# A change to a kernel

A Trainium2 kernel in Tile. Each change is traced through the code before it is run; then its result is given, and at the end why.

## The inputs

From the reference program:

~~~python
D_MODEL = 1024
BATCH = 1
SEQ = 256
DEPTH = 1
CHUNK = 64
Q_BLOCK = 128
HEAD_DIM = 64
N_HEADS_SB = 8
N_HEADS_FOX = 8
D_SB = N_HEADS_SB * HEAD_DIM
D_FOX = N_HEADS_FOX * HEAD_DIM
N_BRANCH = 2
IN_SIZES = (D_SB, D_SB, D_SB, D_SB,
            D_FOX, D_FOX, D_FOX, D_FOX,
            N_HEADS_FOX,
            N_BRANCH * D_MODEL)
D_IN = sum(IN_SIZES)
EPS = 1e-6
NEG_BIG = -1e30
D_MIX = D_MODEL
D_ATTN = D_MIX // 2
D_CONV = D_MIX - D_ATTN
N_HEADS = D_ATTN // HEAD_DIM
N_KV = 2
HPG = N_HEADS // N_KV
KV_DIM = N_KV * HEAD_DIM
N_MIX_GROUPS = D_MIX // HEAD_DIM
CONV_WIDTH = 3
CMP_LEN = 32
CMP_STRIDE = 16
CMP_HIDDEN = 256
SLC_LEN = 64
N_SELECT = 16
WINDOW = 512
N_BUCKETS = 32
MAX_DISTANCE = 128
N_GROUPS = 8
EXPERTS_PER_GROUP = 8
N_EXPERTS = N_GROUPS * EXPERTS_PER_GROUP
TOP_K = 2
D_EXPERT = D_MODEL // 2
MOE_BLOCK = 128
FORCED_SCORE = 1e4
N_IN = D_ATTN + 6 * KV_DIM + 3 * N_HEADS + 3 * D_CONV
_drawn_inputs = setup_inputs
def setup_inputs(seed=0):
    out = dict(first_inputs(seed))
    for name, value in second_inputs(seed + 1).items():
        if name != "x":
            out[name + "_2"] = value
    return out
def setup_inputs(seed=0):
    import zlib
    import numpy as np
    out = dict(_drawn_inputs(seed))
    spreads = {}
    factors = {'b_ada': 2.997,
     'norm_g': 5.418,
     'b_gate': 8.0,
     'b_ada_2': 3.965,
     'norm1_w_2': 5.784,
     'q_norm_w_2': 8.0,
     'k_norm_w_2': 8.0,
     'cmp_pos_k_2': 8.0,
     'cmp_pos_v_2': 3.098,
     'out_norm_w_2': 7.397,
     'norm2_w_2': 7.453,
     'b_group_2': 8.0,
     'b_expert_2': 8.0}
    for name, (base, spread) in spreads.items():
        noise = np.random.default_rng([zlib.crc32(name.encode()), seed]).standard_normal(out[name].shape)
        drawn = base * np.exp(spread * noise) if base else spread * noise
        out[name] = jnp.asarray(drawn.astype(out[name].dtype))
    for name, factor in factors.items():
        out[name] = (out[name] * factor).astype(out[name].dtype)
    return out
~~~

## The kernel

This version passes the check below. Parts that the changes do not touch are left out, as marked.

~~~python
import math
from collections import deque
from contextlib import ExitStack
import numpy as np
import concourse.bass as bass
import concourse.tile as tile
from concourse import mybir
from concourse.bass import ds
from concourse._compat import with_exitstack
F32 = mybir.dt.float32
F32R = mybir.dt.float32r
I32 = mybir.dt.int32
AF = mybir.ActivationFunctionType
OP = mybir.AluOpType
# ... lines 15 to 17 left out
P = 128
D = 1024
S = 256
KC = 8
# ... lines 22 to 25 left out
WBUFS = 3
# ... lines 27 to 71 left out
):
    nc = tc.nc
    V, A, T, G = nc.vector, nc.scalar, nc.tensor, nc.gpsimd
    A.preload_act_table_set("natural_log_exp_and_others")
    def pool(name, bufs=1, side="left", space=None):
# ... lines 77 to 79 left out
        return tc.tile_pool(name=name, bufs=bufs, reuse_waits="tile", **kw)
# ... lines 81 to 83 left out
    def add_slots(name, n, at=0):
        slots[at:at] = [ctx.enter_context(pool(name, n))] * n
# ... lines 86 to 91 left out
    def take():
        slot = slots.pop(0)
        slots.append(slot)
        return slot.tile([P, 4096], F32, tag="w", name="wt")
# ... lines 96 to 109 left out
    def va(name, i=0, n=None):
        o, w = OFF_A[name]
        return sa[:, o + i:o + (w if n is None else i + n)]
    def vb(name, i=0, n=None):
        o, w = OFF_B[name]
        return sb[:, o + i:o + (w if n is None else i + n)]
# ... lines 116 to 118 left out
    ident, negtri, before, bones, m3, msb = (vc(n) for n in ("ident", "negtri", "before", "bones", "m3", "msb"))
# ... lines 120 to 127 left out
    V.tensor_reduce(out=fold, in_=ident.rearrange("p (j n) -> p n j", n=32), axis=AX.X, op=OP.add)
    e8 = cp.tile([P, KC], F32, name="ce")
    A.activation(e8, va("c2"), AF.Exp, scale=-1.0)
    V.tensor_scalar(e8, e8, 1.0, None, op0=OP.add)
    V.reciprocal(e8, e8)
    sc2 = cp.tile([P, KC], F32, name="sc2")
# ... lines 134 to 139 left out
    V.tensor_reduce(out=pick1, in_=ident[:, 0:P:32], axis=AX.X, op=OP.add)
    modc = cp.tile([P, 24], F32, name="modc")
    mod2c = cp.tile([P, 40], F32, name="mod2c")
# ... lines 143 to 145 left out
        A.activation(dst, tmp, AF.Exp, scale=-0.5)
    def row_rstd(src, junk, pool_):
        st = pool_.tile([P, 3], F32, name="rowst", bufs=2)
        A.activation(junk, src, AF.Square, accum_out=st[:, 0:1])
# ... lines 150 to 152 left out
    def mm_tile(name):
        return ps.tile([P, 512], F32, tag=mm_tag[0], name=name, bufs=mm_tag[1])
    todo, ready, after = deque(), deque(), []
    held = [0]
    def add(prep, run, takes=False, dense=False):
        todo.append((prep, run, takes, dense))
    def prepare(most=9):
        while todo and most:
            most -= 1
            prep, run, takes, dense = todo[0]
            if takes and held[0] >= len(slots) or dense and sum(r[2] for r in ready) >= WBUFS - 1:
                break
            todo.popleft()
            held[0] += takes
            ready.append((run, prep(), dense))
    def feed(n=2):
        while n > 0:
            if not ready:
                prepare()
            if not ready:
                break
            run, arg, dense = ready.popleft()
            prepare()
            nxt = run(arg)
            if dense:
                settle()
            if nxt is not None:
                wait, f = nxt if isinstance(nxt, tuple) else (1, nxt)
                after.append([wait, f])
            n -= dense
    def settle(now=False):
        late = after[:]
        after.clear()
        for entry in late:
            entry[0] -= 1
            if entry[0] > 0 and not now:
                after.append(entry)
                continue
            nxt = entry[1]()
            if nxt is not None:
                after.append([1, nxt])
# ... lines 194 to 197 left out
    def finish():
        while after:
            settle(True)
    def product(src, kind, h, evict, h0=0, parts=(0, 1), tag=None):
        c = 4 * len(parts)
        cols = src.shape[-1] // c // S
        st = {"left": cols * len(parts)}
        def fetch(i=0, n=1):
            if "t" not in st:
                st["t"] = take()[:, :src.shape[-1]]
            w = src.shape[-1] // n
            nc.sync.dma_start(st["t"][:, w * i:w * i + w], src[:, w * i:w * i + w])
            return st["t"]
        def prep(s, part):
            st["left"] -= 1
            if not st["left"]:
                held[0] -= 1
            hi = fr.tile([P, 4, S], F32R, tag="wh", name="wh", bufs=WBUFS)
            lo = fr.tile([P, 4, S], F32R, tag="wl", name="wl", bufs=WBUFS)
            wt = st["t"].rearrange("p (c f) -> p c f", c=c)
            split(hi, lo, wt[:, 4 * part:4 * part + 4, S * s:S * s + S])
            return hi, lo
        def run(s, part, w):
            first, last = part == parts[0], part == parts[-1]
            if first:
                st[s] = mm_tile("mm" + kind) if tag is None else ps.tile([P, 512], F32, tag=tag[0], name="mm" + kind, bufs=tag[1])
            for i in range(2):
                pt = st[s][:, S * i:S * i + S]
                for k in range(4):
                    hs = [u[:, h0 + 4 * part + k, :] for u in h]
                    ws = [u[:, k, :] for u in w]
                    lhs, rhs = (ws, hs) if kind == "T" else (hs, ws)
                    mm3(pt, [u[:, P * i:P * i + P] for u in lhs], rhs, first and i == k == 0, last and k == 3, i == 1)
            if last:
                return evict(s, st[s])
        return cols, fetch, prep, run
    def dense(src, kind, h, evict, h0=0, parts=(0, 1), pieces=1, across=False):
        cols, fetch, prep, run = product(src, kind, h, evict, h0, parts)
        keys = [(s, part) for s in range(cols) for part in parts]
        if across:
            keys = [(s, part) for part in parts for s in range(cols)]
        def get(n, key):
            if n == 0:
                for i in range(pieces):
                    fetch(i, pieces)
            return prep(*key)
        for n, key in enumerate(keys):
            add(lambda n=n, key=key: get(n, key), lambda w, key=key: run(*key, w), takes=(n == 0), dense=True)
    def gemv(src, cz, done, pieces=1):
        def run(wt):
            pt = mm_tile("gv")
            for r in range(2):
                for j in range(4):
                    T.matmul(pt[32 * j:32 * j + 32], cz[:, j + 4 * r, :], wt[:, j + 4 * r, :],
                             start=(r == 0), stop=(r == 1))
            row = fr.tile([P, 512], F32, tag="acc", name="gvrow", bufs=2)
            A.copy(row, pt)
            held[0] -= 1
            return lambda: done(row)
        add(lambda: load8(src, pieces), run, takes=True)
    def gemv_v(src, cv, done):
        def run(wt):
            acc = fr.tile([P, 512], F32, tag="acc", name="acc", bufs=2)
            V.tensor_scalar(acc, wt[:, 0, :], cv[:, 0:1], None, op0=OP.mult)
            for k in range(1, KC):
                V.scalar_tensor_tensor(acc, wt[:, k, :], cv[:, k:k + 1], acc, op0=OP.mult, op1=OP.add)
            held[0] -= 1
            return LAG, lambda: done(acc)
        add(lambda: load8(src), run, takes=True)
    def gemv_t(src, cb, dst, bias, pieces=1):
        def run(wt):
            for m in range(4):
                V.tensor_tensor_reduce(out=wt[:, m], in0=wt[:, m], in1=cb, scale=1.0, scalar=0.0,
                                       op0=OP.mult, op1=OP.add, accum_out=dst[:, m:m + 1])
            held[0] -= 1
            V.tensor_add(dst, dst, bias)
# ... lines 274 to 293 left out
    def mod2(n, pe=False):
        if n < TURNED:
            gemv_t(w_ada2[n], c2b, mod2c[:, 4 * n:4 * n + 4], vb("b_ada2", 4 * n, 4))
        elif pe:
            gemv(w_ada2[n], cz2, g2_cols(n - 10))
        else:
            gemv_v(w_ada2[n], sc2, g2_cols(n - 10))
    def split(hi, lo, src):
        A.copy(hi, src)
        V.tensor_sub(lo, src, hi.bitcast(F32))
    def mm3(pt, lhs, rhs, first, last, skip):
        (lh, ll), (rh, rl) = lhs, rhs
        T.matmul(pt, lh, rh, start=first, stop=False, skip_group_check=skip)
        T.matmul(pt, lh, rl, start=False, stop=False, skip_group_check=skip)
        T.matmul(pt, ll, rh, start=False, stop=last, skip_group_check=skip)
    def transposed(h, src_fn, gain, shift, chunks=range(KC), tags=("mm", "mm")):
        pts = []
        for n, c in enumerate(chunks[::2]):
            pt = mm_tile("tp") if tags[n % 2] == "mm" else ps.tile([P, 512], F32, tag="pv", name="tp", bufs=1)
            for i in range(2):
                for a in range(2):
                    T.transpose(pt[:, S * i + P * a:S * i + P * a + P], src_fn(a, c + i), ident)
            pts.append((c, pt))
        def rest():
            ts = []
            for n, (c, pt) in enumerate(pts):
                t = wk.tile([P, 512], F32, tag="t512", name="hTt")
                for i in range(2):
                    half = slice(S * i, S * i + S)
                    g, b = gain[:, c + i:c + i + 1], shift[:, c + i:c + i + 1]
                    if n % 2:
                        V.tensor_scalar(t[:, half], pt[:, half], g, b, op0=OP.mult, op1=OP.add)
                    else:
                        A.activation(t[:, half], pt[:, half], AF.Identity, scale=g, bias=b)
                ts.append((c, t))
            for c, t in ts:
                split(h[0][:, c:c + 2, :], h[1][:, c:c + 2, :], t.rearrange("p (c t) -> p c t", c=2))
        return rest
    def sigmoid(dst, x):
        A.activation(dst, x, AF.Exp, scale=-1.0)
        A.activation(dst, dst, AF.Ln, bias=1.0)
        A.activation(dst, dst, AF.Exp, scale=-1.0)
    def sc_tile(name):
        return ps.tile([P, 512], F32, tag="sc", name=name, bufs=4)
    def softmax(zs, biases, factor):
        mx = wk.tile([P, 2, 2], F32, name="sc_m")
        sm = wk.tile([P, 2, 2], F32, name="sc_l")
        scs = []
        for i, (z, bias) in enumerate(zip(zs, biases)):
            sc = wk.tile([P, 384], F32, tag="w0", name="sc_s", bufs=4)
# ... lines 344 to 348 left out
            A.activation(sc[:, 256:384], sc[:, 256:384], AF.Exp, bias=mx[:, i, 0:1], scale=-1.0,
                         accum_out=sm[:, i, 0:1])
# ... lines 351 to 356 left out
        for i, sc in enumerate(scs):
# ... lines 358 to 362 left out
        for sc in scs:
# ... lines 364 to 372 left out
    def pv_pair(pv, v, ws, cols, start=True, stop=True):
        for w, hs, c in zip(ws, halves, cols):
            T.matmul(pv[hs, 0:256], v[:, 0, c], w[:, 0:256], start=start, stop=False)
        for w, hs, c in zip(ws, halves, cols):
# ... lines 377 to 379 left out
    fr = main.enter_context(pool("fr", side="right"))
    c2b = fr.tile([P, D], F32, name="c2b")
    gain3 = cp.tile([P, KC], F32, name="gain3")
    shift3, g1c = mod2c[:, 16:24], mod2c[:, 32:40]
    lgb = cp.tile([P, 72], F32, name="lgb")
# ... lines 385 to 389 left out
    wr = vb("wr").rearrange("p (j n) -> p j n", j=KC)
    yh = [fr.tile([P, KC, S], F32R, tag="y" + n, name="y" + n) for n in "hl"]
    with ExitStack() as b1:
        p1 = b1.enter_context(pool("p1"))
        wk = b1.enter_context(pool("wk1", 2))
        def everywhere(dst, cols):
            for i in range(2):
                pt = mm_tile("everywhere")
                for k in range(4):
                    T.matmul(pt[:, P * k:P * k + P], cols[:, 4 * i + k:4 * i + k + 1].to_broadcast([P, P]), ident,
                             start=True, stop=True)
                A.copy(dst[:, 512 * i:512 * i + 512], pt)
        gain = p1.tile([P, KC], F32, name="gain")
        hT = [fr.tile([P, KC, S], F32R, tag="h" + n, name="h" + n) for n in "hl"]
        gates = []
        def scaled(dst, scale):
            def evict(s, pt):
                A.activation(dst[:, 2 * s:2 * s + 2, :], pt.rearrange("p (a t) -> p a t", a=2), AF.Copy, scale=scale)
            return evict
        def natural(dst):
            def evict(s, pt):
                A.copy(dst[:, :, S * s:S * s + S], pt.rearrange("p (a n) -> p a n", a=2))
            return evict
        def proj_z(src, dst):
            def evict(s, pt):
                if not dst:
                    dst.append(p1.tile([P, 4, S], F32, tag="z", name="z"))
# ... lines 417 to 421 left out
        def proj_g(src, n0):
            def evict(s, pt):
                if not gates:
                    gates.append(p1.tile([P, 16, S], F32, tag="gates", name="gates"))
# ... lines 426 to 437 left out
        def sb_scores(q, k, hp):
            zs = [sc_tile("zsb") for _ in range(2)]
            for z, hs in zip(zs, halves):
                T.matmul(z[:, 0:256], k[hs, hp, 0:P], q[hs, hp, :], start=True, stop=True)
            for z, hs in zip(zs, halves):
                T.matmul(z[:, 256:384], k[hs, hp, P:S], q[hs, hp, P:S], start=False, stop=True,
                         skip_group_check=True)
            es = []
            for z in zs:
                e = wk.tile([P, 384], F32, tag="w0", name="sbe", bufs=4)
                A.activation(e, z[:, :384], AF.Abs)
                A.activation(e, e, AF.Exp, scale=-1.0)
# ... lines 450 to 454 left out
                es.append(e)
            return zs, es
        def sb_weights(zs, es):
            ws = []
            for z, e in zip(zs, es):
# ... lines 460 to 462 left out
                w = wk.tile([P, 384], F32, tag="w1", name="sbw", bufs=3)
                V.scalar_tensor_tensor(w, z[:, :384], 0.0, msb, op0=OP.min, op1=OP.add)
                A.activation(w, w, AF.Exp)
                ws.append(w)
            return ws
        def fox_scores(q, k, F, hp):
            zs = [sc_tile("zfx") for _ in range(2)]
            sel = [pick[:, 2 * hp + h:2 * hp + h + 1].to_broadcast([P, P]) for h in range(2)]
            for z, hs in zip(zs, halves):
                T.matmul(z[:, 0:256], q[hs, hp, P:S], k[hs, hp, :], start=True, stop=True)
            for z, hs in zip(zs, halves):
                T.matmul(z[:, 256:384], q[hs, hp, 0:P], k[hs, hp, 0:P], start=False, stop=True,
# ... lines 475 to 480 left out
        def gate(n):
            gemv_t(w_ada[4 + n], cb, modc[:, 16 + 4 * n:20 + 4 * n], va("b_ada", 16 + 4 * n, 4))
        mg, hx, acc = [], [], []
        gatec = modc[:, 16:24]
        stats = p1.tile([P, 6, 2], F32, name="stats")
        def proj_o(br):
            def evict(s, pt):
                n0 = 2 * s
                gs = gates[0][:, 8 * br + n0:8 * br + n0 + 2, :]
                V.tensor_mul(gs, pt.rearrange("p (a t) -> p a t", a=2), gs)
                if br:
                    if not mg:
                        mg.extend(fr.tile([P, KC, S], F32R, tag="h" + n, name="m" + n) for n in "hl")
                    g0 = gates[0][:, n0:n0 + 2, :]
                    V.tensor_add(g0, g0, gs)
                    split(mg[0][:, n0:n0 + 2, :], mg[1][:, n0:n0 + 2, :], g0)
            dense(w_o[br], "T", yh, evict, 4 * br, (0,))
        def out1(j):
            def evict(s, pt):
                if not hx:
                    hx.extend(fr.tile([P, KC, S], F32R, tag="y" + n, name="hx" + n) for n in "hl")
                    acc.append(ps.tile([P, 512], F32, tag="pv", name="sums", bufs=1))
                n = 2 * j + s
                for i in range(2):
                    c = 2 * n + i
                    V.scalar_tensor_tensor(xT[:, c], pt[:, S * i:S * i + S], gatec[:, c:c + 1], xT[:, c],
                                           op0=OP.mult, op1=OP.add)
                    A.activation(hx[0][:, c, :], xT[:, c], AF.Copy, scale=gain2[:, c:c + 1])
                sq = wk.tile([P, 512], F32, tag="t512", name="sq")
                A.activation(sq, xT[:, 2 * n:2 * n + 2, :].rearrange("p c t -> p (c t)"), AF.Square)
                def rest():
                    for i in range(2):
                        c = 2 * n + i
                        V.scalar_tensor_tensor(hx[1][:, c, :], xT[:, c], gain2[:, c:c + 1],
                                               hx[0][:, c, :].bitcast(F32), op0=OP.mult, op1=OP.subtract)
                    for q in range(4):
                        i, k = divmod(q, 2)
                        w = final2[:, 2 * n + i:2 * n + i + 1] if k else col[:, 0:1]
                        T.matmul(acc[0][32 * q:32 * q + 32, :S], w.to_broadcast([P, 32]), sq[:, S * i:S * i + S],
                                 start=(n == 0), stop=(n == 3))
                return rest
            dense(w_out[j], "T", mg, evict)
        start = b1.enter_context(ExitStack())
# ... lines 524 to 557 stand in the diff
        for c in range(0, KC, 2):
            pt = sc_tile("px")
            for i in range(2):
# ... lines 561 to 600 stand in the diff
        proj_g(w_in[8], 0)
        gate(0)
        proj_g(w_in[9], 4)
        gate(1)
        mod2(2)
        dense(w_in[4], "T", hT, lambda s, pt: scaled(later[0], -0.125)(s, pt))
        mod2(3)
        dense(w_in[5], "T", hT, lambda s, pt: scaled(later[1], 1.0)(s, pt))
        dense(w_in[6], "N", hT, lambda s, pt: natural(later[2])(s, pt))
        mod2(4)
        proj_z(w_in[7], zb)
        mod2(5)
        proj_o(0)
        proj_g(w_in[10], 8)
        mod2(6)
        proj_g(w_in[11], 12)
        mod2(7)
        nc.sync.dma_start(cs[:, P:], consts[:, P:])
        nc.sync.dma_start(sb, small_b)
        for q in range(4):
# ... lines 621 to 627 stand in the diff
        pick = p1.tile([P, 8], F32R, name="pick")
        for f in Fc:
            V.tensor_scalar(f, m3, 0.0, None, op0=OP.mult)
        V.tensor_copy(pick, ident[:, 0:8])
        wf = sa[:, f0:f0 + 256].rearrange("p (c n) -> p c n", n=32)
        frow = quads(mm_tile("ft"), lambda i: wf[:, i // 2], lambda i: hT[i % 2][:, i // 2, :].bitcast(F32), 16)
        feed()
        ft = mm_tile("ftT")
# ... lines 636 to 638 left out
        A.activation(fa, ft[0:8, :S], AF.Abs, bias=va("bf")[0:8])
        A.activation(fa, fa, AF.Exp, scale=-1.0)
        A.activation(fa, fa, AF.Ln, bias=1.0)
        V.tensor_scalar(fb, ft[0:8, :S], va("bf")[0:8], -1.0, op0=OP.add, op1=OP.mult)
        V.scalar_tensor_tensor(fb, fb, 0.0, fa, op0=OP.max, op1=OP.add)
        V.memset(fa, 1.0)
        V.tensor_tensor_scan(out=fa, data0=fa, data1=fb, initial=0.0, op0=OP.mult, op1=OP.subtract)
        V.tensor_copy(Fc[0][0:8], fa)
        V.tensor_sub(Fc[1][0:8], fa, Fc[0][0:8].bitcast(F32))
        feed()
        for hp in range(4):
            ws = sb_weights(*nxt)
            if hp < 3:
                nxt = sb_scores(qa, ka, hp + 1)
            feed()
            pv = ps.tile([P, 512], F32, tag="pv", name="pvs", bufs=1)
            pv_pair(pv, va_, ws, vcols(hp))
            y_out(pv, za[0][:, hp, :], 0, hp)
        later.extend(qkv())
        feed(4)
        oh = wk.tile([33, 384], F32, tag="w1", name="oh", bufs=3)
        nc.gpsimd.dma_start(oh, buckets)
        feed()
        pt = mm_tile("bv")
        T.matmul(pt[0:8, :384], vb("rel")[0:33], oh, start=True, stop=True)
        bvec = wk.tile([8, 384], F32, tag="t512", name="bvec")
        V.tensor_scalar(bvec, pt[0:8, :384], -1.0, None, op0=OP.mult)
        scr = dram.tile([8, P, 384], F32, name="scr")
        nc.gpsimd.dma_start(scr, bvec[:, None, :].to_broadcast([8, P, 384]))
        feed()
        qb, kb, vb_ = later
        scs = fox_scores(qb, kb, Fc, 0)
        feed(4)
        for hp in range(4):
            nxt = fox_scores(qb, kb, Fc, hp + 1) if hp < 3 else None
            pTs = turned(scs)
            feed(2 if hp else 4)
            pv = ps.tile([P, 512], F32, tag="pv", name="pvf", bufs=1)
            pv_pair(pv, vb_, pTs, vcols(hp))
            y_out(pv, zb[0][:, hp, :], 1, hp)
            scs = nxt
        V.scalar_tensor_tensor(gain2, mod2c[:, 8:16], 1.0, vb("norm1"), op0=OP.add, op1=OP.mult)
        V.tensor_mul(gain2, gain2, va("final"))
        final2 = p1.tile([P, KC], F32, name="final2")
        V.tensor_mul(final2, va("final"), va("final"))
        first2 = product(w_in2[0], "N", hx, lambda s, pt: nat(s, pt))
        shacc = []
        def shift_in(t):
            shacc.append(fr.tile([P, 512], F32, tag="acc", name="acc", bufs=2))
            wt = t.rearrange("p (c f) -> p c f", c=KC)
            V.tensor_scalar(shacc[0], wt[:, 0, :], mod2c[:, 0:1], None, op0=OP.mult)
            for k in range(1, KC):
                V.scalar_tensor_tensor(shacc[0], wt[:, k, :], mod2c[:, k:k + 1], shacc[0], op0=OP.mult, op1=OP.add)
        proj_o(1)
        out1(0)
        add(first2[1], shift_in, takes=True)
        out1(1)
        for part in range(2):
            for n in range(2):
                add(lambda n=n, part=part: first2[2](n, part), lambda w, n=n, part=part: first2[3](n, part, w), dense=True)
        while len(todo) + len(ready) > 2:
            feed(1)
        while after:
            settle(True)
        row = wk.tile([P, S], F32, tag="t256", name="sumrow", bufs=2)
        A.copy(row, acc[0][:, :S])
        pt = sc_tile("pss")
# ... lines 706 to 709 left out
        rstd(st[:, 2], st[:, 0], D, st[:, 3])
# ... lines 711 to 714 left out
        hT = [fr.tile([P, KC, S], F32R, tag="h" + n, name="h2" + n) for n in "hl"]
        pr = ps.tile([P, 512], F32, tag="pv", name="pr", bufs=1)
# ... lines 717 to 731 left out
    with ExitStack() as b2:
        p2 = b2.enter_context(pool("p2"))
        wk = b2.enter_context(pool("wk2", 2))
        mx = [fr.tile([P, KC, S], F32R, tag="y" + n, name="x" + n) for n in "hl"]
# ... lines 736 to 742 left out
        def head_rms(dst, src, ws, after=None):
# ... lines 744 to 746 left out
            def rest():
                pq = mm_tile("hr_p")
                T.matmul(pq[:, :n], bones, sq[:, :n], start=True, stop=True)
                r = wk.tile([P, 512], F32, tag="hr", name="hr_r")
                rstd(r[:, :n], pq[:, :n], HD, r[:, :n])
                m = n // len(ws)
                for i, w in enumerate(ws):
                    c = slice(m * i, m * i + m)
                    V.scalar_tensor_tensor(dst[:, c], src[:, c], w, r[:, c], op0=OP.mult, op1=OP.mult)
                if after is not None:
                    return after()
            return rest
        def mix_rms(src, m0, n):
            def parts():
                split(mx[0][:, m0:m0 + n, :], mx[1][:, m0:m0 + n, :], src.rearrange("p (m t) -> p m t", t=S))
            return head_rms(src, src, [vb("outn", m0 + i, 1) for i in range(n)], parts)
        pt = sc_tile("psh")
        T.matmul(pt, ones, shacc[0], start=True, stop=True)
        sW = wk.tile([P, 512], F32, tag="hr", name="sW")
        A.copy(sW, pt)
        def nat(s, pt):
            cols = slice(S * s, S * s + S)
            for a in range(2):
                V.scalar_tensor_tensor(kv[:, a, cols], pt[:, S * a:S * a + S], rr[:, a:a + 1], sW[:, cols],
                                       op0=OP.mult, op1=OP.add)
        def keys(s, pt):
            flat = kT.rearrange("p b t -> p (b t)")
            A.copy(flat, pt)
            return head_rms(flat, flat, [vb("kn", 1, 1), vb("kn", 2, 1)])
# ... lines 776 to 784 left out
        def compress(i):
            def run(wt):
                row = quads(mm_tile("phid"), lambda c: blks[i][:, c], lambda c: wt[:, c], 16)
                held[0] -= 1
                return lambda: rest(row)
            def rest(row):
                ph = mm_tile("phT")
                for m in range(2):
                    T.matmul(ph[:, 32 * m:32 * m + 32], row[:, P * m:P * m + P], fold, start=True, stop=True)
                e = wk.tile([P, 64], F32, name="ehid")
                V.tensor_scalar(e, ph[:, :64], LOW, None, op0=OP.max)
                sigmoid(e, e)
                hid = hids[i]
                V.memset(hid, 0.0)
                for m in range(2):
                    V.tensor_mul(hid[:, m, :, :NCMP],
                                 ph[:, 32 * m:32 * m + 2 * NCMP].rearrange("p (g n) -> p g n", g=2),
                                 e[:, 32 * m:32 * m + 2 * NCMP].rearrange("p (g n) -> p g n", g=2))
            add(lambda: load(w_cmp[i]).rearrange("p (c f) -> p c f", c=16), run, takes=True)
        cu, cy = [], p2.tile([P, 4, S], F32, name="cy")
        def conv(part):
            def evict(s, pt):
                if not cu:
                    cu.append(p2.tile([P, 4, S], F32, tag="cu", name="cu"))
# ... lines 809 to 817 left out
                for m in range(2 * s, 2 * s + 2):
                    u, z = cu[0][:, m], cy[:, m]
                    V.tensor_scalar(z, u, vb("conv", 8 + m, 1), None, op0=OP.mult)
                    V.scalar_tensor_tensor(z[:, 1:S], u[:, 0:S - 1], vb("conv", 4 + m, 1), z[:, 1:S],
                                           op0=OP.mult, op1=OP.add)
                    V.scalar_tensor_tensor(z[:, 2:S], u[:, 0:S - 2], vb("conv", m, 1), z[:, 2:S],
                                           op0=OP.mult, op1=OP.add)
            dense(w_in2[2 + part], "T", hT, evict)
        def out2(j):
            def evict(s, pt):
                n = 2 * j + s
                for i in range(2):
                    c = 2 * n + i
                    V.scalar_tensor_tensor(xT[:, c], pt[:, S * i:S * i + S], g1c[:, c:c + 1], xT[:, c],
                                           op0=OP.mult, op1=OP.add)
# ... lines 833 to 839 stand in the diff
            for i in range(2):
                c = 2 * n + i
                for a in range(2):
                    T.matmul(lgs[a][:, :72], xT[:, c, P * a:P * a + P], wr[:, c], start=(c == 0), stop=(c == KC - 1))
            for i in range(2):
                q = 2 * (n % 2) + i
# ... lines 846 to 862 stand in the diff
                kd = wk.tile([P, 2, 2, HD], F32, tag="w0", name="kd", bufs=4)
# ... lines 864 to 870 stand in the diff
                for a in range(2):
                    T.transpose(pt[:, S * g + P * a:S * g + P * a + P], kds[2 * i + g][:, a], ident)
            pview = pt.rearrange("p (g t) -> p g t", g=2)
            for par in range(2):
                hs = halves[par]
                for g in range(2):
                    base = pview[hs, g, :]
                    src = bass.AP(tensor=base.tensor, offset=base.offset + par,
                                  ap=[base.ap[0], [2, 16], [16, NCMP]])
                    V.tensor_add(blks[i][hs, :, NCMP * g:NCMP * g + NCMP], src,
                                 vb("pos", 16 * i, 16)[hs, :, None].to_broadcast([HD, 16, NCMP]))
        feed(4)
        sg = p2.tile([P, 2, 24], F32, name="sg")
# ... lines 884 to 896 stand in the diff
        o = OFF_B["cw2"][0]
        pk = sc_tile("pkc")
        for g, hs in enumerate(halves):
            for m in range(2):
                T.matmul(pk[hs, 0:16], sb[:, o + HD * m:o + HD * m + HD], hids[0][:, m, g, 0:16],
                         start=(m == 0), stop=(m == 1))
        kcr = p2.tile([P, 16], F32, name="kcr")
        V.tensor_copy(kcr, pk[:, 0:16])
        kc_rest = head_rms(kc, kcr, [vb("kn", 0, 1)])
# ... lines 906 to 912 stand in the diff
        for g in range(2):
            for m in range(2):
                T.matmul(pk[:, HD * g:HD * g + HD], hid4[:, m, g],
                         sb[:, o + HD * m:o + HD * m + HD], start=(m == 0), stop=(m == 1))
        V.tensor_copy(vcm, pk[:, :P].rearrange("p (g d) -> p g d", g=2))
        show("kc", kc)
        def nsa_scores(s):
            hp, br = divmod(s, 2)
            zs = [sc_tile("zn") for _ in range(2)]
            for z, hs in zip(zs, halves):
                T.matmul(z[:, 0:256], qT[hs, hp, P:S], kT[hs, br, :], start=True, stop=True)
            for z, hs in zip(zs, halves):
                T.matmul(z[:, 256:384], qT[hs, hp, 0:P], kT[hs, br, 0:P], start=False, stop=True,
                         skip_group_check=True)
# ... lines 927 to 933 stand in the diff
        for g, hs in enumerate(halves):
            pt = sc_tile("pcs")
            pv4 = pt[:, :128].rearrange("p (h a n) -> p h a n", h=4, a=2)
            for hp in range(4):
                for a in range(2):
                    T.matmul(pv4[:, hp, a, :], qT[hs, hp, P * a:P * a + P], kc[hs, :], start=True, stop=True)
# ... lines 940 to 947 left out
            V.tensor_sub(l8, l8, m8[:, :, None].to_broadcast([P, 8, 16]))
            A.activation(l8, l8, AF.Exp, scale=-1.0)
            for a in range(2):
                V.tensor_scalar(lc[:, :, a, :], lc[:, :, a, :], rk[:, a:a + 1], None, op0=OP.mult)
# ... lines 952 to 955 left out
            sgv = sg[:, :, 12 * g:12 * g + 12].rearrange("p a (h b) -> p h a b", b=3)[:, :, :, 0]
            V.tensor_mul(s4, s4, sgv)
            pp = wk.tile([P, 2, 4, 32], F32, name="cpp")
            V.memset(pp, 0.0)
            for a in range(2):
# ... lines 961 to 967 stand in the diff
                T.transpose(ptt[:, S * g + P * a:S * g + P * a + P], pps[g][:, a], ident)
        A.copy(pcT.rearrange("p g t -> p (g t)"), ptt)
        pv = None
        rest = None
        for s in range(8):
            hp, br = divmod(s, 2)
# ... lines 974 to 980 stand in the diff
                    T.matmul(pv[hs, 0:S], vcm[32 * hp:32 * hp + 32, g, :], pcT[32 * hp:32 * hp + 32, g, :],
                             start=True, stop=False)
            c0 = 256 + P * br
            pv_pair(pv, kv, pTs, [slice(c0 + HD * g, c0 + HD * g + HD) for g in range(2)], False, br == 1)
            if rest is not None:
                rest()
                rest = None
            if br == 1:
# ... lines 989 to 1008 stand in the diff
    pt = mm_tile("pss2")
    for a in range(2):
        T.matmul(pt[:, a:a + 1], row[:, P * a:P * a + P], pick1, start=True, stop=True)
    rstd(r2, pt[:, 0:2], D, rr)
    for a in range(2):
        V.scalar_tensor_tensor(lg[:, a, :], lgs[a][:, :72], r2[:, a:a + 1], lgb, op0=OP.mult, op1=OP.add)
    show("lg", lg)
    main.close()
    add_slots("ring_d", 2, 7)
# ... lines 1018 to 1020 left out
    xp = p3.tile([P, 2, D], F32, name="xp")
    gain, shift = gain3, shift3
# ... lines 1023 to 1030 left out
    for a in range(2):
        A.activation(xp[:, a].rearrange("p (j n) -> p j n", j=4), yacc[:, :, S * a:S * a + S], AF.Copy,
                     scale=r2[:, a:a + 1])
    rev = vc("rev8")[:, None, :].to_broadcast([P, 2, 8])
    def bc(t, n=8):
        return t[:, :, None].to_broadcast([P, 2, n])
# ... lines 1037 to 1040 left out
        V.tensor_reduce(out=m, in_=src, axis=AX.X, op=OP.max)
        V.tensor_tensor(q, src, bc(m), op=OP.is_equal)
        V.tensor_mul(q, q, rev)
        V.tensor_reduce(out=b, in_=q, axis=AX.X, op=OP.max)
        V.tensor_tensor(q, q, bc(b), op=OP.is_equal)
# ... lines 1046 to 1050 left out
    V.tensor_mul(e8, lg[:, :, 8:72].rearrange("p a (g j) -> p a j g", j=8), goh[:, :, None, :].to_broadcast([P, 2, 8, 8]))
    V.tensor_reduce(out=el, in_=e8, axis=AX.X, op=OP.add)
    m1, oh1 = first_max(el, "r1")
    rest = wk.tile([P, 2, 8], F32, name="rest")
    V.scalar_tensor_tensor(rest, oh1, NEG, el, op0=OP.mult, op1=OP.add)
    m2, oh2 = first_max(rest, "r2")
# ... lines 1057 to 1059 left out
    def spread(dst, src):
        V.tensor_mul(dst.rearrange("p a (g j) -> p a g j", j=8), src[:, :, None, :].to_broadcast([P, 2, 8, 8]),
                     goh[:, :, :, None].to_broadcast([P, 2, 8, 8]))
# ... lines 1063 to 1065 left out
    pt = mm_tile("pps")
# ... lines 1067 to 1071 left out
    V.scalar_tensor_tensor(posm, pt[:, 0:2 * NE].rearrange("p (a e) -> p a e", a=2), 1.0, M, op0=OP.add, op1=OP.mult)
# ... lines 1073 to 1077 left out
    V.tensor_reduce(out=wt2[:, 0], in_=gx, axis=AX.X, op=OP.add)
    V.tensor_sub(wt2[:, 1], m2, m1)
    A.activation(wt2[:, 1], wt2[:, 1], AF.Exp)
    V.scalar_tensor_tensor(wt2[:, 2], wt2[:, 1], 1.0, wt2[:, 0], op0=OP.add, op1=OP.mult)
# ... lines 1082 to 1091 left out
    V.tensor_reduce(out=cnt[:, NE:], in_=cnt[:, 0:NE], axis=AX.X, op=OP.max)
    V.tensor_copy(cnti, cnt)
    late = p3.tile([P, 2, NE], F32, name="late")
    V.tensor_scalar(late, posm, float(CAP), None, op0=OP.is_ge)
# ... lines 1096 to 1100 left out
    for e in range(NE):
# ... lines 1102 to 1128 left out
        hs = wk.tile([P, S], F32, name="hs")
# ... lines 1130 to 1134 left out
        pt = ps.tile([P, 512], F32, tag="t", name="ptr")
# ... lines 1136 to 1145 left out
        py = ps.tile([P, S], F32, tag="h", name="py")
# ... lines 1147 to 1237 left out
def _lay_out(i):
# ... lines 1239 to 1248 left out
    w_ada, b_ada = f["w_ada"][0], f["b_ada"][0]
    wa2, ba2 = f["w_ada_2"][0], f["b_ada_2"][0]
    sh1, sc1, g1, sh2, sc2, g2 = (np.arange(D) + D * n for n in range(6))
    order2 = np.concatenate([sh1, sc1, sh2, sc2, g1, g2])
    w_in = f["w_in"][0]
# ... lines 1254 to 1310 left out
~~~

## The check

Each version is built for the chip and then run in the instruction-level simulator with its race detector on. The run must end, and the outputs must be finite and agree with the reference within bounds. A version can fail by a data race, a semaphore race, a deadlock, NaN or inf, wrong values, a read of memory that it has not written, or a refusal by the build. The simulator fills memory that was never written with NaN and refuses most reads of bytes that still belong to an earlier tile. Tile gives a tile its slot at its first write; tiles of one tag take their slots in the order in which the code first writes them, while other ready work may be reordered; a deadlock over slots is found when the kernel is built.

## Change 1, to the kernel above

~~~diff
--- before.py
+++ after.py
@@ -524,34 +524,10 @@
         start.enter_context(tc.manual_schedule(engines={ENG.Activation, ENG.DVE, ENG.PE}))
         cb = p1.tile([P, D], F32, name="cb")
         everywhere(cb, va("c"))
-        everywhere(c2b, sc2)
-        def quarter(n, tiles):
-            for m, t in enumerate(tiles):
-                nc.sync.dma_start(t, w_ada[n][:, D * m:D * m + D])
-            def work(m):
-                o = 4 * n + m
-                V.tensor_tensor_reduce(out=tiles[m], in0=tiles[m], in1=cb, scale=1.0, scalar=0.0,
-                                       op0=OP.mult, op1=OP.add, accum_out=modc[:, o:o + 1])
-                if m == 3:
-                    o = 4 * n
-                    V.tensor_add(modc[:, o:o + 4], modc[:, o:o + 4], va("b_ada", o, 4))
-                    if n > 1:
-                        c = slice(o - 8, o - 4)
-                        V.scalar_tensor_tensor(gain[:, c], modc[:, o:o + 4], 1.0, va("norm_g")[:, c], op0=OP.add, op1=OP.mult)
-            return work
-        def spare_y():
-            ts = [fr.tile([P, 2, D], F32, tag="y" + n, name="wy") for n in "hl"]
-            return [t[:, m] for t in ts for m in range(2)]
-        def spare_qk():
-            return [p1.tile([P, D], F32, tag=n, name="wqk") for n in "qkvz"]
         xn = p1.tile([P, 4, D], F32, tag="gates", name="xn")
         x_sb = xn[:, 2:4]
-        scale0 = quarter(2, spare_y())
         for a in range(2):
             nc.sync.dma_start(x_sb[:, a], x[P * a:P * a + P, :])
-        shift0 = quarter(0, spare_qk())
-        for m in range(4):
-            scale0(m)
         for a in range(2):
             r = row_rstd(x_sb[:, a], xn[:, a], wk)
             V.tensor_scalar(xn[:, a], x_sb[:, a], r, None, op0=OP.mult)
@@ -561,40 +537,78 @@
                 for a in range(2):
                     T.transpose(pt[:, S * i + P * a:S * i + P * a + P], x_sb[:, a, P * (c + i):P * (c + i) + P], ident)
             A.copy(xT[:, c:c + 2, :], pt.rearrange("p (c t) -> p c t", c=2))
+        def modulation(q, tiles):
+            work = []
+            for i, n in enumerate((2 + q // 2, q // 2)):
+                for m in range(2):
+                    o, t = 4 * n + 2 * (q % 2) + m, tiles[2 * i + m]
+                    nc.sync.dma_start(t, w_ada[n][:, D * (o % 4):D * (o % 4) + D])
+                    work.append((o, t))
+            def rest():
+                for o, t in work:
+                    V.tensor_tensor_reduce(out=t, in0=t, in1=cb, scale=1.0, scalar=0.0, op0=OP.mult, op1=OP.add,
+                                           accum_out=modc[:, o:o + 1])
+                c = slice(2 * q, 2 * q + 2)
+                o = slice(8 + 2 * q, 10 + 2 * q)
+                V.tensor_add(modc[:, o], modc[:, o], va("b_ada", 8 + 2 * q, 2))
+                V.scalar_tensor_tensor(gain[:, c], modc[:, o], 1.0, va("norm_g", 2 * q, 2), op0=OP.add, op1=OP.mult)
+                V.tensor_add(modc[:, c], modc[:, c], va("b_ada", 2 * q, 2))
+            return rest
+        def spare(q):
+            if q % 2:
+                return [p1.tile([P, D], F32, tag=n, name="wqk") for n in "qkvz"]
+            ts = [fr.tile([P, 2, D], F32, tag="y" + n, name="wy") for n in "hl"]
+            return [t[:, m] for t in ts for m in range(2)]
         src_fn = lambda a, c: xn[:, a, P * c:P * c + P]
-        rest0 = transposed(hT, src_fn, gain, modc[:, 0:8], range(4), ("mm", "pv"))
-        for m in range(4):
-            shift0(m)
-        rest0()
-        evicts = {}
-        firsts = [product(w_in[n], kind, hT, lambda s, pt, n=n: evicts[n](s, pt), tag=tag)
-                  for n, kind, tag in ((0, "T", ("sc", 4)), (1, "T", ("sc", 4)), (2, "N", None))]
-        held[0] += 3
-        for _, fetch, _, _ in firsts:
-            fetch(0, 2)
-        scale1 = quarter(3, spare_y())
-        shift1 = quarter(1, spare_qk())
-        for _, fetch, _, _ in firsts:
-            fetch(1, 2)
-        rest1 = transposed(hT, src_fn, gain, modc[:, 0:8], range(4, 8), ("mm", "pv"))
-        units = [(p, s) for p in firsts for s in range(2)]
-        for i, ((_, _, prep, run), s) in enumerate(units):
-            run(s, 0, prep(s, 0))
-            if i in (2, 3):
-                scale1(2 * i - 4)
-                scale1(2 * i - 3)
-            elif i > 3:
-                shift1(2 * i - 8)
-                shift1(2 * i - 7)
-        rest1()
+        evicts, first, sums = {}, {}, {}
+        def fetch1(n, q):
+            if q == 0:
+                first[n] = take()
+                held[0] += 1
+            nc.sync.dma_start(first[n][:, D * q:D * q + D], w_in[n][:, D * q:D * q + D])
+        def prep1(n, q):
+            held[0] -= q == 3
+            hi = fr.tile([P, 2, 512], F32R, tag="wh", name="wh", bufs=WBUFS)
+            lo = fr.tile([P, 2, 512], F32R, tag="wl", name="wl", bufs=WBUFS)
+            split(hi, lo, first[n][:, D * q:D * q + D].rearrange("p (k f) -> p k f", k=2))
+            return hi, lo
+        def run1(n, q, w):
+            for s in range(2):
+                if q == 0:
+                    sums[n, s] = sc_tile("mm1") if n < 2 else mm_tile("mm1")
+                for i in range(2):
+                    pt = sums[n, s][:, S * i:S * i + S]
+                    for k in range(2):
+                        hs = [u[:, 2 * q + k, :] for u in hT]
+                        ws = [u[:, k, S * s:S * s + S] for u in w]
+                        lhs, rhs = (hs, ws) if n == 2 else (ws, hs)
+                        mm3(pt, [u[:, P * i:P * i + P] for u in lhs], rhs, q == i == k == 0, q == 3 and k == 1, i == 1)
+            if q == 3:
+                for s in range(2):
+                    evicts[n](s, sums[n, s])
+        rests = [modulation(0, spare(0))]
+        for n in range(3):
+            fetch1(n, 0)
+        for q in range(4):
+            turn = transposed(hT, src_fn, gain, modc[:, 0:8], range(2 * q, 2 * q + 2), (("mm", "pv")[q % 2],))
+            if q == 0:
+                everywhere(c2b, sc2)
+            rests[q]()
+            turn()
+            if q < 3:
+                rests.append(modulation(q + 1, spare(q + 1)))
+                for n in range(3):
+                    fetch1(n, q + 1)
+                for n in range(3):
+                    run1(n, q, prep1(n, q))
         def qkv():
             q, k = (p1.tile([P, 4, S], F32, tag=n, name=n) for n in "qk")
             return q, k, p1.tile([P, 2, 512], F32, tag="v", name="v")
         qa, ka, va_ = qkv()
         za, zb, later = [], [], []
         evicts.update({0: scaled(qa, 0.125), 1: scaled(ka, 1.0), 2: natural(va_)})
-        for (_, _, prep, run), s in units:
-            add(lambda prep=prep, s=s: prep(s, 1), lambda w, run=run, s=s: run(s, 1, w), dense=True)
+        for n in range(3):
+            add(lambda n=n: prep1(n, 3), lambda w, n=n: run1(n, 3, w), dense=True)
         mod2(0)
         proj_z(w_in[3], za)
         mod2(1)
@@ -621,7 +635,7 @@
             row_bias(g2c[32 * q:32 * q + 32], S * q)
         prepare(1)
         start.close()
-        feed(6)
+        feed(3)
         nxt = sb_scores(qa, ka, 0)
         f0 = OFF_A["wf"][0]
         Fc = [p1.tile([P, S], F32R, name="F" + n) for n in "hl"]
@@ -833,7 +847,7 @@
                 sq = fr.tile([P, 512], F32, tag="acc", name="sq2", bufs=2)
                 A.activation(sq, xT[:, 2 * n:2 * n + 2, :].rearrange("p c t -> p (c t)"), AF.Square)
                 return lambda: logits(n, sq)
-            dense(w_out2[j], "T", mx, evict, 0, (1, 0))
+            dense(w_out2[j], "T", mx, evict, 0, (1, 0), across=True)
         def logits(n, sq):
             if not lgs:
                 lgs.extend(sc_tile("plg") for _ in range(3))
@@ -846,17 +860,26 @@
                 T.matmul(lgs[2][32 * q:32 * q + 32, :S], ones[:, 0:32], sq[:, S * i:S * i + S],
                          start=(n < 2), stop=(n > 1))
         dense(w_in2k, "T", hT, keys)
+        mod2(8)
         dense(w_in2[1], "T", hT, queries)
         compress(0)
+        mod2(9)
         compress(1)
-        mod2(8)
         conv(1)
-        mod2(9)
+        mod2(10)
         conv(2)
-        mod2(10)
+        mod2(11)
         conv(0)
-        mod2(11)
+        add(lambda: None, lambda _: finish())
+        out2(0)
+        out2(1)
         feed(4)
+        V.scalar_tensor_tensor(gain3, mod2c[:, 24:32], 1.0, vb("norm2"), op0=OP.add, op1=OP.mult)
+        pt = mm_tile("plb")
+        for j in range(KC):
+            T.matmul(pt[:, :72], shift3[:, j:j + 1].to_broadcast([P, P]), wr[:, j], start=(j == 0), stop=(j == KC - 1))
+        V.tensor_add(lgb, pt[:, :72], vb("br"))
+        V.tensor_mul(wr, wr, gain3[:, :, None].to_broadcast([P, KC, 72]))
         kds = []
         for i in range(2):
             for g in range(2):
@@ -864,7 +887,7 @@
                 for a in range(2):
                     G.tensor_copy(kd[:, a], kv[:, a, None, P * i + HD * g:P * i + HD * g + HD].to_broadcast([P, 2, HD]))
                 kds.append(kd)
-        feed()
+        feed(2)
         for i in range(2):
             pt = sc_tile("pbk")
             for g in range(2):
@@ -884,13 +907,13 @@
         o = OFF_B["wg"][0]
         wg = sb[:, o:o + 256].rearrange("p (c n) -> p c n", n=32)
         grow = quads(mm_tile("pgl"), lambda i: wg[:, i // 2], lambda i: hT[i % 2][:, i // 2, :].bitcast(F32), 16)
-        feed()
+        feed(2)
         pt = mm_tile("pgt")
         for a in range(2):
             T.matmul(pt[:, 24 * a:24 * a + 24], grow[:, P * a:P * a + P], fold[:, 0:24], start=True, stop=True)
         V.tensor_scalar(sg, pt[:, 0:48].rearrange("p (a n) -> p a n", a=2), LOW, None, op0=OP.max)
         sigmoid(sg, sg)
-        feed()
+        feed(2)
         show("qT", qT)
         kc = p2.tile([P, 16], F32, name="kc")
         vcm = p2.tile([P, 2, HD], F32, name="vcm")
@@ -906,7 +929,7 @@
         hid4 = p2.tile([P, 2, 2, 4, 32], F32, tag="pc", name="hid4")
         for m in range(2):
             V.tensor_copy(hid4[:, m], hids[1][:, m, :, None, :].to_broadcast([P, 2, 4, 32]))
-        feed()
+        feed(2)
         kc_rest()
         o += P
         pk = sc_tile("pvc")
@@ -927,7 +950,7 @@
             f = sg[:, :, 3 * hp + 1 + br:24:12].rearrange("p a g -> p g a")
             return softmax(zs, [bt[:, hp], bt[:, 4 + hp]], f)
         scs = nsa_scores(0)
-        feed()
+        feed(0)
         pcT = p2.tile([P, 2, S], F32, tag="pc", name="pcT")
         rk = vc("rowok")
         pps = []
@@ -961,7 +984,7 @@
                 V.tensor_mul(pp[:, a, :, 0:16], lc[:, :, a, :], s4[:, :, a, None].to_broadcast([P, 4, 16]))
             pps.append(pp)
         nxt = nsa_scores(1)
-        feed()
+        feed(0)
         ptt = sc_tile("pct")
         for g in range(2):
             for a in range(2):
@@ -974,7 +997,7 @@
             pTs = turned(scs)
             scs = nxt
             nxt = nsa_scores(s + 2) if s < 6 else None
-            feed()
+            feed((1, 1, 1, 1, 1, 1, 0, 0)[s])
             if br == 0:
                 pv = ps.tile([P, 512], F32, tag="pv", name="pvn", bufs=1)
                 for g, hs in enumerate(halves):
@@ -989,20 +1012,9 @@
                 t = wk.tile([P, S], F32, tag="t256", name="mt", bufs=2)
                 A.copy(t, pv[:, :S])
                 rest = mix_rms(t, hp, 1)
-        while todo or ready:
-            feed()
-        out2(0)
-        out2(1)
-        prepare()
         rest()
-        settle(True)
-    add_slots("ring_c", 3, 1)
-    V.scalar_tensor_tensor(gain3, mod2c[:, 24:32], 1.0, vb("norm2"), op0=OP.add, op1=OP.mult)
-    pt = mm_tile("plb")
-    for j in range(KC):
-        T.matmul(pt[:, :72], shift3[:, j:j + 1].to_broadcast([P, P]), wr[:, j], start=(j == 0), stop=(j == KC - 1))
-    V.tensor_add(lgb, pt[:, :72], vb("br"))
-    V.tensor_mul(wr, wr, gain3[:, :, None].to_broadcast([P, KC, 72]))
+        finish()
+    add_slots("ring_c", 3, 3)
     drain()
     row = fr.tile([P, 512], F32, tag="acc", name="sumrow2", bufs=2)
     A.copy(row[:, :S], lgs[2][:, :S])
~~~

### Trace

**1. Hunks in order.**
- Start-up: `quarter`, `spare_y`, `spare_qk` and `firsts` give way to `modulation`, `spare`, `fetch1`, `prep1` and `run1`. These touch tags `yh/yl`, `q/k/v/z`, `wh/wl`, `sc`, `mm` and `pv`, plus `held`. `everywhere(c2b, sc2)` moves later.
- Six queued units become three, and `feed(6)` becomes `feed(3)`.
- `out2`: `across=True`, so two sums are open at once in tag `mm`.
- Queue of the second half: `mod2(8..11)` moves earlier, a `finish()` entry is added, and `out2(0)`, `out2(1)` are queued before the attention loop.
- The `gain3`, `lgb` and `wr` block moves up to just after the first `feed(4)`.
- Feed counts change. The tail loses `while todo or ready`, and `ring_c` is inserted at index 3.

**2. Modulation indices.** `o = 4 * n + 2 * (q % 2) + m` with n in (2+q//2, q//2).
- q=0 gives 8, 9, 0, 1. q=1 gives 10, 11, 2, 3. q=2 gives 12, 13, 4, 5. q=3 gives 14, 15, 6, 7.
- The source columns `D * (o % 4)` are those the old `quarter` used.
- `rest` then biases columns 8+2q..9+2q, forms `gain[:, 2q:2q+2]`, and biases shift columns 2q..2q+1. All sixteen columns are reduced, then biased once.
- `transposed` gets `range(2q, 2q+2)`, a single entry c=2q, and reads gain and shift columns 2q and 2q+1. `rests[q]()` precedes `turn()`, so the columns are written first.

**3. Spare tiles.** `[P, 2, D]` is 8192 bytes, equal to `[P, KC, S]`. `[P, D]` is 4096, equal to `[P, 4, S]` and `[P, 2, 512]`. The q=2 tiles reuse the `y` slots after `rests[0]`, which stands earlier in the code. The q=3 tiles reuse `qkvz` after `rests[1]`. The real q, k, v are first written by evicts after `rests[3]`. No cycle arises.

**4. First products.** `first[n][:, D * q:D * q + D]` holds chunks 2q and 2q+1 of width 512. `prep1` views it as [P,2,512], 4096 bytes in `wh`/`wl` as before.
- `fetch1(n, q+1)` stands before the next trip's `prep1`, and quarter 3 is fetched at q=2, so the queued `prep1(n, 3)` reads written bytes.
- Operand order: `(hs, ws) if n == 2 else (ws, hs)` matches kinds T, T, N.
- `held` rises by 3 at q=0 and falls by 3 in the q=3 preps.

**5. Accumulation bits.** `q == i == k == 0` starts only the first matmul of each bank. The Trainium skill's PSUM page says a `first_mm` matmul clears the bits of the whole bank over the written quadrants. So i=1, starting without it, overwrites on first touch, then accumulates. Later trips never start again. M is 128, so all quadrants are covered.

**6. PSUM tiles under the manual schedule.** Do the four `sc` sums block anything? The `px` tiles are drained by `A.copy(xT...)` beforehand, and nothing takes `sc` again before `feed(3)`. `sums[2,0]` and `sums[2,1]` hold two `mm` slots from q=0 on, and at q=2 the transpose takes a third.
- The `mm_tag` value is left out. PSUM has eight banks; `sc` has 4 and `pv` has 1, which leaves room for three.
- At q=0 the transpose holds one slot while `everywhere` passes two tiles, each drained by its own `A.copy`. The in-order streams then run: DVE `rests[0]`, ACT `turn`, split, PE. No engine waits on a later instruction of its own.

**7. `feed(3)`.** Three dense entries each evict both columns, so all six evicts happen before `sb_scores(qa, ka, 0)`. `natural(va_)` is included. `hT` is rebound much later, after these closures have run.

**8. Queue of the second half, counted.** The loop before b2 leaves two entries, the last parts of `first2`. They are units 1-2. Keys are 3-4, queries 5-8, and the three convs 9-20. Then comes `finish`, then `out2(0)` at 21-24 and `out2(1)` at 25-28.
- Feeds: 4, 2, 4, 2, 2, 2, 0, 0 give 16 before the loop. The loop gives 1 at s=0..5, reaching 22.
- Does compress read `blks` too early? After `feed(4)` and `feed(2)` the count is 6, and compress(0) stands after unit 8. `blks` is written between, before the next `feed(4)`. The kd copies read `kv` after units 1-2. Both orders hold.
- `hids` come from the settle after unit 9, in that same `feed(4)`, before the `pk` matmuls.
- qT: the last query rest settles at unit 9, before `nsa_scores(0)`.

**9. Does `out2` read `mx` before it is written?** At s=4 the feed runs `finish` first, which empties `after`, including the conv's norm work; then unit 21. Unit 22 runs at s=5. With parts (1, 0) and `across`, keys are (0,1), (1,1), (0,0), (1,0), so 21 and 22 read chunks 4..7. The attention heads write chunks 0..3 through `mix_rms(t, hp, 1)`. Units 23 onward read those, and no feed runs at s=6 or s=7. The final `rest()` precedes `drain()`. The split is exact. The conv's own `mix_rms` call is in left-out lines.

**10. The two open sums against `hr_p`.** From s=5 to `drain()` two `mm` slots are held. `rest()` at s=6 and after the loop takes `mm_tile("hr_p")`. With two slots this would deadlock: part 0 needs `mx`, which needs `hr_p`. With three, one slot remains, used and released each time. Step 6's third tile beside two held sums likewise calls for three, and eight banks allow it.

**11. Moved constants.** `gain3` reads `mod2c` 24:32 (mod2 6, 7) and `shift3` 16:24 (mod2 4, 5), both run in the first half. `lgb` uses `wr` before `V.tensor_mul(wr, ...)`; `logits` uses it afterwards, as before. `g1c` (mod2 8, 9) is computed around the queries, before any `out2` evict. `TURNED` is left out; `g2_cols(n - 10)` suggests 10, which makes 8 and 9 the `gemv_t` form without an `acc` tile.

**12. Logits and tail.** The first `out2` evict is unit 23, in `drain()`, so the three `plg` tiles take `sc` after attention. n runs 0, 1, 2, 3, matching `start=(c == 0)` and `start=(n < 2)`. The remaining units use `fr`, `cp`, `ps` and ring tiles, none from the closed p2 or wk. `ring_c` at index 3 only changes slot order; a ring tile still waits for its slot's release. `drain`'s body is left out; it stood there before and had to run the `out2` units.

**13. Weighing.** No fault was met. The riskiest new access is the early `out2` matmul on `mx`, closed by the count of 22 in `feed((1, 1, 1, 1, 1, 1, 0, 0)[s])` together with `finish()`. The residual risk is a deadlock over `mm` slots if fewer than three exist. The forecast is that the version will pass.

Verdict before the run: it passes the check (chance of passing: 83 in 100).

### Result

The version passed the check.

## Why change 1 passed

A near version read memory that it had not written, or went out of bounds:

~~~text
RuntimeError: Attempt to read data for sbuf tensor xh_2926 (id: 301) accessed memory that's potentially conflicting with
  - hxh_2571 (line 501, id: 270)
~~~

From that version to this one (the hunks that bear on the fault; 5 others are left out):

~~~diff
--- before.py
+++ after.py
@@ -916,5 +930,5 @@
         for m in range(2):
             V.tensor_copy(hid4[:, m], hids[1][:, m, :, None, :].to_broadcast([P, 2, 4, 32]))
-        feed(0)
+        feed(2)
         kc_rest()
         o += P
@@ -984,5 +998,5 @@
             scs = nxt
             nxt = nsa_scores(s + 2) if s < 6 else None
-            feed()
+            feed((1, 1, 1, 1, 1, 1, 0, 0)[s])
             if br == 0:
                 pv = ps.tile([P, 512], F32, tag="pv", name="pvn", bufs=1)
~~~

The easiest place to break is `out2` running inside the attention loop. With `across=True` and parts `(1, 0)`, its first two units read `mx` chunks 4 to 7, and the next two read chunks 0 to 3. Chunks 0 to 3 are written one at a time, a pair of heads each, by `mix_rms(t, hp, 1)`, whose `rest` runs one trip late. The line that keeps this right is `feed((1, 1, 1, 1, 1, 1, 0, 0)[s])`. Sixteen dense units run before the loop and six inside it. Unit 20 ends the convs, the queued `finish()` then empties `after`, and units 21 and 22 run at s=4 and s=5. Unit 23 waits for `drain()`, after the last `rest()`.

The near version had `feed()`, whose default is 2, and `feed(0)` after `hid4`. With the other feed counts as in this version (five hunks are left out), that gives 14 units before the loop, 22 by s=3, and units 23 and 24 at s=4. The `rest` for head pair 1 comes later in that trip, so only chunk 0 of 0 to 3 was written. `mx` shares tag `"y" + n` with `hx`. The message names a read of `xh` meeting bytes of `hxh`; the reader is likely the second k of unit 23, since no instruction is printed. The rule is the checker's, from the message: most reads of bytes still belonging to an earlier tile are refused, this one among them.

On a chip. No chip run of this version is shown, and a pass in the simulator leaves that open.

The trace in hindsight. The forecast was right. Step 9 decided it, resting on the count in step 8, which recounts to 16 before the loop and 22 at s=5. One sentence of step 9 is too wide: "Units 23 onward read those" holds for units 23, 24, 27 and 28, while units 25 and 26, the first two of `out2(1)`, read chunks 4 to 7 again. The forecast does not turn on it.

Step 10's doubt, whether three `mm` slots exist, and step 6's slots under the manual schedule are settled for the build by the pass. Both rested on the left-out `mm_tag` value. Step 11 guessed `TURNED`, step 12 left the body of `drain` open, and step 9 left the conv's own `mix_rms` call open. The pass shows that these did not break this run, without showing their lines.

To carry over. When queued work is moved ahead of the loop that produces its operand chunk by chunk, count the units each feed runs, default argument included, and find the trip where the first unit reading a late chunk falls, against the trip that writes that chunk.
